# A change to a kernel

A Trainium2 kernel in Tile. Each change is traced through the code before it is run; then its result is given, and at the end why.

## The inputs

From the reference program:

~~~python
D_MODEL = 1024
BATCH = 1
SEQ = 512
DEPTH = 1
CTX_LEN = 256
GRID_W = 64
CHUNK = 64
N_DIR = 2
GLA_HEADS = 4
GLA_DK = 64
GLA_DV = 128
GLA_RANK = 16
GLA_TAU = 16.0
GLA_QK = GLA_HEADS * GLA_DK
GLA_V = GLA_HEADS * GLA_DV
GDN_HEADS = 4
GDN_DK = 128
GDN_DV = 128
GDN_QK = GDN_HEADS * GDN_DK
GDN_V = GDN_HEADS * GDN_DV
CONV_K = 3
CONV_CH = 2 * GDN_QK + GDN_V
EPS = 1e-6
SPLIT_SIZES = (GLA_QK, GLA_QK, GLA_V, GLA_V, N_DIR * GLA_RANK,
               GDN_QK, GDN_QK, GDN_V, GDN_V, N_DIR * GDN_HEADS, N_DIR * GDN_HEADS,
               2 * D_MODEL)
D_IN = sum(SPLIT_SIZES)
DEPTH_2 = 2
HEAD_DIM = 64
NSA_HEADS = 4
NSA_KV_HEADS = 1
CMP_LEN = 32
CMP_STRIDE = 16
CMP_HIDDEN = 128
SEL_BLOCK = 64
SEL_TOP = 16
NSA_WINDOW = 512
MLA_HEADS = 4
MLA_Q_RANK = 256
MLA_KV_RANK = 128
MLA_NOPE = 64
MLA_ROPE = 32
MLA_V = 64
ROPE_THETA = 10000.0
SWA_HEADS = 8
SWA_KV_HEADS = 1
SWA_WINDOW = 128
REL_BUCKETS = 32
REL_MAX_DIST = 512
N_BIAS_HEADS = NSA_HEADS + SWA_HEADS
NEG = -1e30
def setup_inputs(seed=0):
    out = dict(first_inputs(seed))
    for name, value in second_inputs(seed + 1).items():
        if name != "x":
            out[name + "_2"] = value
    return out
def setup_inputs(seed=0):
    import zlib
    import numpy as np
    out = dict(_drawn_inputs(seed))
    spreads = {}
    factors = {'c_ctx': 2.693,
     'gla_ub': 5.999,
     'gla_onorm': 4.464,
     'gdn_onorm': 4.427,
     'b_gate': 4.251,
     'mla_q_norm_2': 3.016,
     'swa_sinks_2': 6.147}
    for name, (base, spread) in spreads.items():
        noise = np.random.default_rng([zlib.crc32(name.encode()), seed]).standard_normal(out[name].shape)
        drawn = base * np.exp(spread * noise) if base else spread * noise
        out[name] = __import__('jax').numpy.asarray(drawn.astype(out[name].dtype))
    for name, factor in factors.items():
        out[name] = (out[name] * factor).astype(out[name].dtype)
    return out
~~~

## The kernel

This version passes the check below. Parts that the changes do not touch are left out, as marked.

~~~python
import math
from contextlib import ExitStack
from itertools import zip_longest
import numpy as np
import concourse.bass as bass
import concourse.tile as tile
from concourse import mybir
F32 = mybir.dt.float32
F32R = mybir.dt.float32r
I32 = mybir.dt.int32
AF = mybir.ActivationFunctionType
ALU = mybir.AluOpType
AX = mybir.AxisListType
PSUM = bass.MemoryType.PSUM
DRAM = bass.MemoryType.DRAM
P = 128
D = 1024
KT = D // P
T = 512
TC = 256
TA = T + TC
NT = T // P
NTC = TC // P
EPS = 1e-6
NEG = -1e30
X0 = TC
def const_tables():
    c = {}
    s, t = np.arange(P)[:, None], np.arange(64)[None, :]
    m = s % 64
    c["mx_f"] = np.where(t < m, 0.0, -NEG)
    c["mx_b"] = np.where(t > m, 0.0, -NEG)
    c["mn_f"] = np.where(m <= t, 0.0, NEG)
    c["mn_b"] = np.where(m >= t, 0.0, NEG)
    t = np.arange(P)[None, :]
    c["lev"] = (s // 64 == t // 64) & (s // 32 != t // 32)
    c["blk4"] = s // 32 == np.arange(4)[None]
    c["blk2"] = m // 32 == np.arange(2)[None]
    return {k: np.ascontiguousarray(v, np.float32) for k, v in c.items()}
def const_tables_gla():
    c = {}
    s, t = np.arange(P)[:, None], np.arange(P)[None, :]
    c["diag2"] = 2.0 * np.eye(P)
    for m in (64, 32, 16, 8, 4, 2, 1):
        c[f"gl{m}"] = (s // (2 * m) == t // (2 * m)) & (s // m != t // m)
    return {k: np.ascontiguousarray(v, np.float32) for k, v in c.items()}
def const_tables_tri():
    c = {}
    s, t = np.arange(P)[:, None], np.arange(P)[None, :]
    same = s // 64 == t // 64
    c["tri_f"] = same & (s <= t)
    c["tri_b"] = same & (s >= t)
    c["tri_a"] = same
    return {k: np.ascontiguousarray(v, np.float32) for k, v in c.items()}
def t5_bucket(d):
    d = np.maximum(d, 0)
    large = 16 + (np.log(np.maximum(d, 1).astype(np.float32) / np.float32(16))
                  / np.float32(math.log(512 / 16)) * np.float32(16)).astype(np.int32)
    return np.where(d < 16, d, np.minimum(large, 31))
def const_tables_2():
    c = {}
    for name, top, window in (("hot", 511, T), ("hots", 255, P)):
        y = np.arange(top + P + 1)
        dist = top - y
        ok = (dist >= 0) & (dist < window)
        a = np.zeros((P, y.size))
        a[t5_bucket(dist), y] = ok
        a[32] = np.where(ok, 0.0, NEG)
        c[name] = a
    hot = {k: np.ascontiguousarray(v, np.float32) for k, v in c.items()}
    c = {}
    i = np.arange(P)
    c["causal"] = np.concatenate([np.zeros((P, T - P)), np.where(i[None] <= i[:, None], 0.0, NEG)], axis=1)
    c["late"] = np.repeat((i >= 31)[:, None].astype(float), 4, 1)
    inv = np.float32(10000.0) ** (-np.arange(16, dtype=np.float32) / np.float32(16))
    ang = inv[:, None] * np.arange(T, dtype=np.float32)[None]
    rope = np.zeros((P, T))
    rope[64:80] = rope[80:96] = np.cos(ang)
    rope[96:112] = -np.sin(ang)
    rope[112:128] = np.sin(ang)
    c["rope"] = rope
    return {k: np.ascontiguousarray(v, np.float32) for k, v in c.items()}, hot
def packed(tables):
    at, n = {}, 0
    for name, v in tables.items():
        at[name] = (n, v.shape[1])
        n += v.shape[1]
    return at, n
TABLES = (const_tables(), *const_tables_2(), const_tables_gla(), const_tables_tri())
BANKS = {"mm": "A", "sm": "EBB", "cm0": "AC", "cm1": "A", "tr": "D", "f": "B", "b": "C", "o": "D", "g": "E",
         "st": "BBCCDE", "s": "B", "ot": "C", "oo": "DE", "nv": "A", "nk": "A", "nc": "B", "nq": "A", "ng": "A", "lq": "A", "lk": "A", "gb": "AABBCCDE", "sq": "A", "mp": "AABC", "gp": "A", "lx": "AE", "ly": "B", "gt": "B", "fa": "A", "fb": "A", "fc": "A", "mt": "D", "ga": "A", "ro": "AABBCCDE"}
class K:
    def __init__(self, tc, ins, ctx, dbg=None):
        self.tc, self.nc, self.ins, self.ctx = tc, tc.nc, ins, ctx
        self.dbg = dbg or (lambda *a: None)
        self.n = 0
        self.flip = 0
        self.tables = {}
        self.turn = {}
    def pool(self, name, bufs=1, space=None, stack=None, side=None):
        kw = {} if space is None else {"space": space}
        if side:
            kw["side"] = side
        return (stack or self.ctx).enter_context(self.tc.tile_pool(name=name, bufs=bufs, **kw))
    def t(self, pool, shape, dt=F32, tag=None, bufs=None):
        self.n += 1
        kw = {} if bufs is None else {"bufs": bufs}
        return pool.tile(list(shape), dt, tag=tag or f"t{self.n}", name=f"{tag or 't'}_{self.n}", **kw)
    def one(self, stack, shape, dt=F32, side=None):
        self.n += 1
        return self.t(self.pool(f"p{self.n}", stack=stack, side=side), shape, dt)
    def ps(self, name="sm"):
        self.turn[name] = self.turn.get(name, -1) + 1
        tags = BANKS[name]
        tag = tags[self.turn[name] % len(tags)]
        return self.t(self.psum, [P, 512], F32, tag=tag, bufs=1 + (tag in "ABC"))
    def load_tables(self, which, stack=None, side=None, rows=P, t=None):
        at, n = packed(TABLES[which])
        if t is None:
            t = self.t(self.pool(f"tables{which}", stack=stack, side=side), [P, n], F32)
        self.nc.sync.dma_start(t[:rows], self.ins[f"const{which}"][:rows])
        self.tables.update({name: t[:, a:a + m] for name, (a, m) in at.items()})
    def const(self, name):
        return self.tables[name]
def mm(k, out, lhsT, rhs, start=True, stop=True, **kw):
    return k.nc.tensor.matmul(out, lhsT, rhs, start=start, stop=stop, **kw)
def tr(k, out, in_):
    return k.nc.tensor.transpose(out, in_, k.ident[:in_.shape[0], :in_.shape[0]])
def flat(ap):
    names = " ".join(f"d{i}" for i in range(len(ap.shape)))
    return ap.rearrange(f"{names} -> ({names})") if len(ap.shape) > 1 else ap
def bc(ap, shape):
    return ap.to_broadcast(shape)
def split(k, raw, hi, lo):
    k.nc.scalar.copy(hi, raw)
    k.flip += 1
    eng = k.nc.gpsimd if k.flip % 2 else k.nc.vector
    eng.tensor_tensor(lo, raw, hi.bitcast(F32), op=ALU.subtract)
class Weights:
    def __init__(self, k, src, pieces, kt=KT, width=P):
        w = src.rearrange("(kt p) n -> p kt n", p=P)
        self.per = max(1, 512 // width)
        self.tiles = []
        gaps, at0 = [], 0
        for at, n in sorted((at, n) for _, n, at in pieces) + [(width, 0)]:
            if at > at0:
                gaps.append((at0, at))
            at0 = at + n
        for k0 in range(0, kt, self.per):
            n = min(self.per, kt - k0)
            raw, hi, lo = (k.t(k.wpool, [P, n, width], dt, tag=tag, bufs=k.w_bufs)
                           for tag, dt in (("wraw", F32), ("whi", F32R), ("wlo", F32R)))
            for g0, g1 in gaps:
                k.nc.gpsimd.memset(raw[:, :, g0:g1], 0.0)
            for col, m, at in pieces:
                k.nc.sync.dma_start(raw[:, :, at:at + m], w[:, k0:k0 + n, col:col + m])
            split(k, raw, hi, lo)
            self.tiles.append((hi, lo))
    def __call__(self, kt, c0, n):
        return [x[:, kt % self.per, c0:c0 + n] for x in self.tiles[kt // self.per]]
def three(k, out, a, b, first, last):
    (ahi, alo), (bhi, blo) = a, b
    mm(k, out, ahi, bhi, start=first, stop=False)
    mm(k, out, ahi, blo, start=False, stop=False)
    mm(k, out, alo, bhi, start=False, stop=last)
def project(k, w, h, n=T, c0=0, tag="mm", step=T):
    ps = k.ps(tag)
    m = h[0].shape[1]
    for a in range(0, n, step):
        b = min(a + step, n)
        for kt in range(m):
            three(k, ps[:, a:b], w(kt, c0, P), [x[:, kt, a:b] for x in h], kt == 0, kt == m - 1)
    return ps[:, :n]
def by_tokens(k, w, h, tt, n, ps=None, kts=range(KT)):
    ps = k.ps("mm") if ps is None else ps
    for kt in kts:
        three(k, ps[:, :n], [x[:, kt, tt * P:tt * P + P] for x in h], w(kt, 0, n), kt == 0, kt == KT - 1)
    return ps[:, :n]
def power(k, out, x, scale, eps):
    nc = k.nc
    nc.vector.tensor_scalar(out, x, scale, eps, op0=ALU.mult, op1=ALU.add)
    nc.gpsimd.tensor_tensor(out, out, k.mhalf[:out.shape[0], :out.shape[1]], op=ALU.pow)
def rms_rows(k, pool, x, n, tag):
    nc = k.nc
    junk = k.t(pool, [P, n], F32, tag="junk", bufs=2)
    ss = k.t(pool, [P, 1], F32, tag=tag + "ss", bufs=4)
    nc.scalar.activation(junk, x, AF.Square, accum_out=ss)
    r = k.t(pool, [P, 1], F32, tag=tag + "r", bufs=4)
    power(k, r, ss, 1.0 / n, EPS)
    return r
def setup(k):
    nc = k.nc
    k.cpool = k.pool("consts")
    k.dram = k.pool("dram", space=DRAM)
    k.psum = k.pool("psum", space=PSUM)
    k.wpool = k.pool("w")
    k.w_bufs = 4
    k.ident = k.t(k.cpool, [P, P], F32)
    k.mhalf = k.t(k.cpool, [P, 32], F32)
    nc.vector.memset(k.mhalf, -0.5)
    k.ones = k.t(k.cpool, [P, P], F32)
    nc.vector.memset(k.ones, 1.0)
def load_vectors(k, stack):
    nc, ins, pool = k.nc, k.ins, k.cpool
    first = [("c", "c", 8), ("c_ctx", "c_ctx", 8)]
# ... lines 206 to 209 left out
    k.vec = {}
# ... lines 211 to 213 left out
        st = k.t(tmp, [P, P])
# ... lines 215 to 220 left out
        ps = k.ps("st")
# ... lines 222 to 232 left out
def modulate(k, hx, hc, lhs, tab, tri, room):
    nc, ins = k.nc, k.ins
    V, A, G = nc.vector, nc.scalar, nc.gpsimd
# ... lines 236 to 256 left out
        for kt in range(KT):
# ... lines 258 to 270 left out
                ps = k.ps("st")
# ... lines 272 to 276 left out
        ps = k.ps("st")
# ... lines 278 to 287 left out
        for v, src, (hi, lo) in ((1, cT, hc), (0, xT, hx)):
# ... lines 289 to 293 left out
def silu2(k, out, x, tmp=None):
    tmp = out if tmp is None else tmp
    k.nc.scalar.activation(tmp, x, AF.Tanh, scale=0.5)
    k.nc.vector.scalar_tensor_tensor(out, tmp, 1.0, x, op0=ALU.add, op1=ALU.mult)
def first_block(k, es):
    spill = {n: k.t(k.dram, [m, P, T], F32) for n, m in (("ma", 8), ("bg", 4), ("mb", 8))}
    spill["gt"] = k.t(k.dram, [2, 512], F32)
    win = k.ins["w_in"][0]
    with ExitStack() as e0:
        rq = k.t(k.cpool, [P, NT, 4], F32)
        op = k.pool("o", stack=e0, side="right")
        with ExitStack() as e1:
            hx = [k.one(e1, [P, KT, T], F32R) for _ in range(2)]
            big = k.pool("fb", stack=e1)
            tab = k.t(big, [P, packed(TABLES[0])[1]])
            s = {"kn": k.t(big, [P, 6, 4, P], F32), "v": k.t(big, [P, 6, 4, P], F32),
                 "kc": k.t(big, [P, 4, TC], F32), "kq": k.t(big, [P, 4, 8, P], F32), "rq": rq}
            oa = k.t(op, [P, NT, 4, P], F32, tag="o", bufs=1)
            with ExitStack() as e2:
                hc = [k.one(e2, [P, KT, TC], F32R) for _ in range(2)]
                tri = k.one(e2, [P, 3 * P])
                lhs = k.t(big, [P, KT, 2], F32)
                modulate(k, hx, hc, lhs, tab, tri, [s[n] for n in ("kn", "v", "kq")])
                with ExitStack() as e3:
                    bias_rows(k, e3)
                k.dbg("hx_hi", hx[0].bitcast(F32))
                k.dbg("hx_lo", hx[1].bitcast(F32))
                cp = k.pool("conv", stack=e2)
                with ExitStack() as e3:
                    k.load_tables(3, e3, side="right")
                    lp = k.pool("gla", stack=e3, side="right")
                    gates = small_block(k, big, lp, win, hx, hc)
                    gla(k, lp, win, hx, hc, gates, oa, 0)
                    convs(k, cp, win, hx, hc, 0, s)
                    gla(k, lp, win, hx, hc, gates, oa, 1)
                    k.dbg("oa", oa)
                convs(k, cp, win, hx, hc, 1, s)
            gp = k.pool("gdnp", stack=e1, side="right")
            gc = k.pool("gdnc", stack=e1, side="right")
            fp = k.pool("fill", stack=e1)
            ya = [k.one(e1, [P, 4, T], F32R) for _ in range(2)]
            gla_out(k, fp, win, hx, oa, ya)
            ob = k.t(op, [P, NT, 4, P], F32, tag="o", bufs=1)
            units = [gdn_prepare(k, gp, gc, gates, pp, s) for pp in range(2)]
            for pp in [0, 1, 0, 1, 0, 1]:
                ready = next(units[pp])
                if ready:
                    units[pp] = ready
            gdn_chains(k, gp, gc, gates, s, units, ob)
            fillers(k, fp, win, hx, lhs, ya, spill)
            k.dbg("rq", rq)
            k.dbg("ob", ob)
        x = k.t(k.pool("x", stack=es), [P, NT, D], F32)
        k.lpool = k.pool("layer", stack=es)
        k.nc.sync.dma_start(x, k.ins["x"][0].rearrange("(t p) d -> p t d", p=P))
        merge(k, ob, rq, spill, x)
    return x
def residual_gate(k, pool, lhs, spill):
    nc = k.nc
    ps = k.ps("mm")
    for kt in range(KT):
        for j in range(2):
            w = k.t(k.wpool, [P, 512], F32, tag="wraw", bufs=k.w_bufs)
            nc.sync.dma_start(w, k.ins["w_mod"][0, kt * P:(kt + 1) * P, 2 * D + 512 * j:2 * D + 512 * j + 512])
            mm(k, ps[32 * j:32 * j + 2], lhs[:, kt], w, kt == 0, kt == KT - 1)
    y = k.t(pool, [P, T], F32, tag="fill", bufs=2)
    for j in range(2):
        nc.vector.tensor_copy(y[32 * j:32 * j + 1], ps[32 * j:32 * j + 1])
        nc.sync.dma_start(spill["gt"][j:j + 1], y[32 * j:32 * j + 1])
def fillers(k, pool, win, hx, lhs, ya, spill):
    nc = k.nc
    for b in range(4):
        y = k.t(pool, [P, T], F32, tag="fill", bufs=2)
        silu2(k, y, project(k, Weights(k, win, [(3104 + P * b, P, 0)]), hx, T, tag='fa', step=256))
        nc.sync.dma_start(spill["bg"][b], y)
    for b in range(16):
        if b == 12:
            residual_gate(k, pool, lhs, spill)
        y = k.t(pool, [P, T], F32, tag="fill", bufs=2)
        ps = project(k, Weights(k, win, [(3632 + P * b, P, 0)]), hx, T, tag='fb', step=256)
        nc.scalar.activation(y, ps, AF.Tanh, bias=k.bgate2[:, b:b + 1], scale=0.5)
        if b < 8:
            if b % 2 == 0:
                w = Weights(k, k.ins["w_gla_out"][0], [(P * b, 256, 0)], kt=4, width=256)
            ps = project(k, w, ya, T, b % 2 * P, tag='fc', step=256)
            nc.vector.scalar_tensor_tensor(y, y, 1.0, ps, op0=ALU.add, op1=ALU.mult)
            nc.sync.dma_start(spill["ma"][b], y)
        else:
            nc.sync.dma_start(spill["mb"][b - 8], y)
def rows_out(k, mT, src, done):
    for c in range(0, D, 256):
        w = Weights(k, src, [(c, 256, 0)], width=256)
        ps = [k.ps("ro")[:, :256] for _ in range(NT)]
        for kt in (range(8),):
            for tt in range(NT):
                by_tokens(k, w, mT, tt, 256, ps[tt], kt)
        for tt in range(NT):
            done(tt, c, ps[tt])
def merge(k, ob, rq, spill, x):
    nc, ins = k.nc, k.ins
    V, A, G = nc.vector, nc.scalar, nc.gpsimd
    with ExitStack() as es:
        yb = [k.one(es, [P, 4, T], F32R) for _ in range(2)]
        mT = [k.one(es, [P, KT, T], F32R) for _ in range(2)]
        gt, bm, fg = (k.one(es, [P, D]) for _ in range(3))
        pool = k.pool("merge", stack=es)
        for pp in range(2):
            heads = slice(2 * pp, 2 * pp + 2)
            ss = k.t(pool, [P, NT, 2], F32, tag="oss", bufs=2)
            r2 = k.t(pool, [P, NT, 2], F32, tag="or2", bufs=2)
            rf = rq[:, :, heads]
            for i in range(8):
                junk = k.t(pool, [P, P], F32, tag="bjunk", bufs=2)
                A.activation(junk, ob[:, i // 2, 2 * pp + i % 2], AF.Square, accum_out=ss[:, i // 2, i % 2:i % 2 + 1])
            V.tensor_tensor(r2, rf, rf, op=ALU.mult)
            V.tensor_tensor(ss, ss, r2, op=ALU.mult)
            power(k, ss.rearrange("p t h -> p (t h)"), ss.rearrange("p t h -> p (t h)"), 1.0 / P, EPS)
            V.tensor_tensor(ss, ss, rf, op=ALU.mult)
            V.tensor_tensor(ob[:, :, heads], ob[:, :, heads], bc(ss[:, :, :, None], [P, NT, 2, P]), op=ALU.mult)
            for h in (2 * pp, 2 * pp + 1):
                y = k.t(pool, [P, T], F32, tag="y", bufs=3)
                nc.sync.dma_start(y, spill["bg"][h])
                ps = k.ps("mt")
                for i in range(NT):
                    tr(k, ps[:, i * P:(i + 1) * P], ob[:, i, h])
                y4, p4 = (a.rearrange("p (i u j) -> p i u j", u=2, j=64) for a in (y, ps))
                for u in range(2):
                    V.scalar_tensor_tensor(y4[:, :, u], p4[:, :, 1 - u], k.vec["gdn_onorm"][:, 0:1], y4[:, :, u],
                                           op0=ALU.mult, op1=ALU.mult)
                split(k, y, yb[0][:, h], yb[1][:, h])
        nc.sync.dma_start(gt, flat(spill["gt"]).partition_broadcast(P))
        nc.sync.dma_start(bm, ins["b_mod"][0, 2 * D:].partition_broadcast(P))
        nc.sync.dma_start(fg, ins["final_g"].partition_broadcast(P))
        V.tensor_tensor(gt, gt, bm, op=ALU.add)
        V.tensor_scalar(gt, gt, 0.25, None, op0=ALU.mult)
        for b2 in range(4):
            w = Weights(k, ins["w_gdn_out"][0], [(256 * b2, 256, 0)], kt=4, width=256)
            for u in range(2):
                b = 2 * b2 + u
                g, m = (k.t(pool, [P, T], F32, tag=tag, bufs=3) for tag in "gm")
                nc.sync.dma_start(g, spill["mb"][b])
                nc.sync.dma_start(m, spill["ma"][b])
                ps = project(k, w, yb, T, u * P, tag='mp')
                V.scalar_tensor_tensor(g, g, 1.0, ps, op0=ALU.add, op1=ALU.mult)
                G.tensor_tensor(m, m, g, op=ALU.add)
                split(k, m, mT[0][:, b], mT[1][:, b])
        sq = k.t(pool, [P, NT, 4], F32)
        def done(tt, c, ps):
            t = k.t(pool, [P, 256], F32, tag="rt", bufs=2)
            V.tensor_tensor(t, ps, gt[:, c:c + 256], op=ALU.mult)
            xs = x[:, tt, c:c + 256]
            (V if c == D - 256 else G).tensor_tensor(xs, xs, t, op=ALU.add)
            A.activation(t, xs, AF.Square, accum_out=sq[:, tt, c // 256:c // 256 + 1])
            if c == D - 256:
                r = k.t(pool, [P, 1], F32, tag="mr", bufs=4)
                V.tensor_reduce(r, sq[:, tt], op=ALU.add, axis=AX.X)
                power(k, r, r, 1.0 / D, EPS)
                V.scalar_tensor_tensor(x[:, tt], x[:, tt], r, fg, op0=ALU.mult, op1=ALU.mult)
        rows_out(k, mT, ins["w_o"][0], done)
def gla_out(k, pool, win, hx, oa, ya):
    nc = k.nc
    V, A, G = nc.vector, nc.scalar, nc.gpsimd
    junk = k.t(pool, [P, T], F32, tag="fill", bufs=2)[:, :P]
    ss = k.t(pool, [P, 16], F32)
    for i in range(16):
        A.activation(junk, oa[:, i // 4, i % 4], AF.Square, accum_out=ss[:, i:i + 1])
# ... lines 460 to 465 left out
        ps = k.ps("gt")
# ... lines 467 to 470 left out
def softplus_tail(k, u, e):
    nc = k.nc
    for a, b in zip(u, e):
        nc.vector.scalar_tensor_tensor(b, a, -1.0, a, op0=ALU.mult, op1=ALU.max)
    for b in e:
        nc.scalar.activation(b, b, AF.Exp, scale=-1.0)
    for b in e:
        nc.scalar.activation(b, b, AF.Ln, bias=1.0)
def small_block(k, pool, lpool, win, hx, hc):
    nc, ins = k.nc, k.ins
    V, A, G = nc.vector, nc.scalar, nc.gpsimd
# ... lines 482 to 497 left out
    ps = k.ps()
# ... lines 499 to 503 left out
    V.tensor_scalar(beta, beta, 0.5, 0.5, op0=ALU.mult, op1=ALU.add)
# ... lines 505 to 509 left out
    V.scalar_tensor_tensor(u, u, 0.0, e, op0=ALU.max, op1=ALU.add)
# ... lines 511 to 515 left out
    ps = k.ps()
# ... lines 517 to 529 left out
    V.tensor_tensor(ekl, tot, gam, op=ALU.subtract)
    V.tensor_scalar(ekl, ekl, 0.0, None, op0=ALU.min)
# ... lines 532 to 547 left out
        ps = k.ps()
# ... lines 549 to 555 left out
def gla(k, pool, win, hx, hc, g, oa, b):
    nc, ins = k.nc, k.ins
    V, A, G = nc.vector, nc.scalar, nc.gpsimd
# ... lines 559 to 569 left out
        V.scalar_tensor_tensor(gg[d], gg[d], 0.0, cum[d], op0=ALU.min, op1=ALU.subtract)
# ... lines 571 to 574 left out
    G.tensor_tensor(cum[1], cum[1], gg[1], op=ALU.subtract)
# ... lines 576 to 584 left out
    A.activation(qT, project(k, w, hx, T, tag='ga'), AF.Copy, scale=0.125)
# ... lines 586 to 589 left out
        A.copy(v[:, t].rearrange("p h e -> p (h e)"), by_tokens(k, w, h, tt, 256, k.ps('ga')[:, :256]))
# ... lines 591 to 600 left out
        G.tensor_tensor(e, e, kT, op=ALU.mult)
# ... lines 602 to 613 left out
    st = k.t(pool, [P, NT, 2, P], F32, tag="ast", bufs=1)
# ... lines 615 to 683 left out
        ps = k.ps()
# ... lines 685 to 689 left out
def conv_block(k, pool, win, hx, hc, blk, y, out, bank):
    nc = k.nc
    V, A, G = nc.vector, nc.scalar, nc.gpsimd
# ... lines 693 to 712 left out
    ps = project(k, w, hx, T, tag=bank, step=256).rearrange("p (r c) -> p r c", c=64)
    A.copy(pad[:, 1:9, 1:65], ps)
    def tap(j):
        return pad[:, j // 3:j // 3 + 8, j % 3:j % 3 + 64], k.conv[:, j, blk:blk + 1]
    acc = y[:, -T:].rearrange("p (r c) -> p r c", c=64)
    part = k.t(pool, [P, T], F32, tag="th", bufs=1).rearrange("p (r c) -> p r c", c=64)
    A.activation(acc, ps, AF.Copy, scale=tap(4)[1])
# ... lines 720 to 732 left out
        V.scalar_tensor_tensor(acc, src, c, acc, op0=ALU.mult, op1=ALU.add)
    V.tensor_tensor(acc, acc, part, op=ALU.add)
# ... lines 735 to 738 left out
def by_tile(ap):
    return ap.rearrange("p (t a) (b j) -> p t (a b) j", a=2, b=2)
def convs(k, pool, win, hx, hc, pp, s):
    nc = k.nc
    V, A, G = nc.vector, nc.scalar, nc.gpsimd
    kn, v, kc, kq, rq = (s[n] for n in ("kn", "v", "kc", "kq", "rq"))
    for hd in (2 * pp, 2 * pp + 1):
        y = k.t(pool, [P, TA], F32, tag="y", bufs=2)
        conv_block(k, pool, win, hx, hc, 4 + hd, y, None, f"cm{pp}")
        rk = k.t(pool, [P, 6], F32, tag="rk", bufs=2)
        for a, n in ((0, 2), (2, 4)):
            ps = k.ps("tr")
            for t in range(n):
                tr(k, ps[:, t * P:(t + 1) * P], y[:, (a + t) * P:(a + t + 1) * P])
            for t in range(n):
                junk = k.t(pool, [P, P], F32, tag="sq", bufs=1)
                A.activation(junk, ps[:, t * P:(t + 1) * P], AF.Square, accum_out=rk[:, a + t:a + t + 1])
            power(k, rk[:, a:a + n], rk[:, a:a + n], 1.0, 4 * EPS)
            V.tensor_tensor(kn[:, a:a + n, hd], ps[:, :n * P].rearrange("p (t d) -> p t d", d=P),
                            bc(rk[:, a:a + n, None], [P, n, P]), op=ALU.mult)
            ps = k.ps("tr")
            for t in range(n):
                tr(k, ps[:, t * P:(t + 1) * P], kn[:, a + t, hd])
            if a:
                A.copy(by_tile(kq[:, hd])[:, :, 0:4:3],
                       ps.rearrange("p (t u j) -> p t u j", u=2, j=64))
            else:
                A.copy(kc[:, hd], ps[:, :n * P])
    for hd in (2 * pp, 2 * pp + 1):
        y = k.t(pool, [P, TA], F32, tag="y", bufs=2)
        conv_block(k, pool, win, hx, hc, 8 + hd, y, None, f"cm{pp}")
        for a, n in ((0, 2), (2, 4)):
            ps = k.ps("tr")
            for t in range(n):
                tr(k, ps[:, t * P:(t + 1) * P], y[:, (a + t) * P:(a + t + 1) * P])
            A.activation(v[:, a:a + n, hd], ps[:, :n * P].rearrange("p (t d) -> p t d", d=P), AF.Copy, scale=0.5)
    for hd in (2 * pp, 2 * pp + 1):
        y = k.t(pool, [P, TA], F32, tag="y", bufs=2)
        q = by_tile(kq[:, hd])[:, :, 1:3].rearrange("p t u j -> p t (u j)")
        conv_block(k, pool, win, hx, None, hd, y[:, :T], q, f"cm{pp}")
        ps = k.ps("tr")
        for t in range(NT):
            sq = k.t(pool, [P, P], F32, tag="sq", bufs=1)
            A.activation(sq, q[:, t], AF.Square)
            mm(k, ps[:, t:t + 1], sq, k.ones[:, 0:1])
        r = k.t(pool, [P, NT], F32, tag="rqh", bufs=2)
        power(k, r, ps[:, :NT], 1.0, 4 * EPS)
        for u in range(2):
            G.tensor_scalar(rq[64 - 64 * u:128 - 64 * u, :, hd], r[64 * u:64 * u + 64], 128.0 ** -0.5, 0.0,
                            op0=ALU.mult, op1=ALU.add)
def gdn_prepare(k, pool, late, g, pp, s):
    nc = k.nc
    V, A, G = nc.vector, nc.scalar, nc.gpsimd
    kc, kq = s["kc"], s["kq"]
    tags = ('g', 'f', 'b') if pp == 0 else ('tr', 'g')
    at = [0]
    def ps_(early=False):
        at[0] += 1
        return k.ps(tags[0] if early else tags[at[0] % len(tags)])
    def part(u):
        return slice(64 * u, 64 * u + 64)
    hv = "p (h t j) -> p h t j"
    KK = k.t(pool, [P, 2, 6, 64], F32, tag="KK", bufs=1)
    KQ = k.t(pool, [P, 2, 4, 64], F32, tag="KQ", bufs=1)
    ps = ps_(True)
    pv = ps[:, :256].rearrange(hv, h=2, t=2)
    for h in range(2):
        for c in range(4):
            kk = kc[:, 2 * pp + h, 64 * c:64 * c + 64]
            mm(k, pv[part(c % 2), h, c // 2], kk, kk)
    A.copy(KK[:, :, :2], pv)
    for tp in range(2):
        ps = ps_(True)
# ... lines 812 to 817 left out
        for u in range(2):
            A.copy(KK[part(u), :, 2 + 2 * tp:4 + 2 * tp], pv[part(u), :, :, 64 * u:64 * u + 64])
            V.tensor_copy(KQ[part(u), :, 2 * tp:2 * tp + 2], pv[part(u), :, :, 64 - 64 * u:128 - 64 * u])
    AT = k.t(pool, [P, 2, 2, 4, 64], F32, tag="AT", bufs=2)
    Ls = []
    lraw = k.t(k.dram, [2, P, 768], F32, tag="lraw", bufs=2)
    def each(name, d):
        return bc(g[name][:, :, 4 * d + 2 * pp:4 * d + 2 * pp + 2].rearrange("p t h -> p h t")[:, :, :, None],
                  [P, 2, 6, 64])
    for d in range(2):
        row = k.t(pool, [P, 2, 6, 64], F32, tag="row", bufs=2)
        for u in range(2):
            nc.sync.dma_start(row[part(u)].rearrange("p h t j -> p (h t j)"),
                              flat(g["rows"][u, 4 * d + 2 * pp:4 * d + 2 * pp + 2]).partition_broadcast(64))
        V.tensor_tensor(row, row, each("gam", d), op=ALU.subtract)
        L = k.t(pool, [P, 2, 6, 64], F32, tag="L", bufs=4)
        V.tensor_tensor(L.rearrange("p h t j -> p (h t) j"), row.rearrange("p h t j -> p (h t) j"),
                        bc(k.const("mx_" + "fb"[d])[:, None], [P, 12, 64]), op=ALU.max)
        A.activation(L, L, AF.Exp, scale=-1.0)
        G.tensor_tensor(L, L, each("beta", d), op=ALU.mult)
        V.tensor_tensor(L, L, KK, op=ALU.mult)
# ... lines 839 to 844 left out
    N = 112
    lt = k.t(pool, [N, 32, 32], F32, tag="lt", bufs=1)
    X = k.t(pool, [N, 32, 32], F32, tag="X", bufs=1)
# ... lines 848 to 883 left out
    TT = k.t(pool, [P, 2, 2, 6, 64], F32, tag="TT", bufs=2)
    for d in range(2):
        G.tensor_tensor(TT[:, d].rearrange("p h t (b j) -> p (h t) b j", b=2),
                        bc(cmp[1][:, d, :, None, :], [P, 12, 2, 32]),
                        bc(k.const("blk2")[:, None, :, None], [P, 12, 2, 32]), op=ALU.mult)
    for tp in range(3):
        ts = slice(2 * tp, 2 * tp + 2)
        for d in range(2):
            Tm, B = (z.rearrange("p (a b) -> p a b", b=P)
                     for z in k.t(late, [P, 2, 512], F32, tag="TmB", bufs=2).rearrange("p a b -> a p b"))
            for h in range(2):
                G.tensor_tensor(Tm[:, 2 * h:2 * h + 2].rearrange("p t (q j) -> p t q j", q=4),
                                bc(cmp[0][:, d, 6 * h + 2 * tp:6 * h + 2 * tp + 2, None, :], [P, 2, 4, 32]),
                                bc(k.const("blk4")[:, None, :, None], [P, 2, 4, 32]), op=ALU.mult)
                V.tensor_tensor(B[:, 2 * h:2 * h + 2].rearrange("p t (u j) -> p t u j", u=2),
                                bc(Ls[d][:, h, ts, None, :], [P, 2, 2, 64]),
                                bc(k.const("lev").rearrange("p (u j) -> p u j", u=2)[:, None], [P, 2, 2, 64]),
                                op=ALU.mult)
            yps = ps_()[:, :256].rearrange("p (n j) -> p n j", j=64)
            for n in range(4):
                mm(k, yps[:, n], B[:, n], TT[:, d, n // 2, 2 * tp + n % 2])
            Y = k.t(late, [P, 4, 64], F32, tag="Y", bufs=2)
            A.copy(Y, yps)
            d2 = ps_()[:, :256].rearrange("p (n j) -> p n j", j=64)
            for n in range(4):
                mm(k, d2[:, n], Tm[:, n], Y[:, n])
            V.tensor_tensor(TT[:, d, :, ts], TT[:, d, :, ts], d2.rearrange("p (h t) j -> p h t j", h=2),
                            op=ALU.subtract)
            bt = g["beta"][:, ts, 4 * d + 2 * pp:4 * d + 2 * pp + 2].rearrange("p t h -> p h t")
            G.tensor_tensor(TT[:, d, :, ts], TT[:, d, :, ts], bc(bt[:, :, :, None], [P, 2, 2, 64]), op=ALU.mult)
    k.dbg(f"TT{pp}", TT)
    yield TT, AT
def gdn_chains(k, early, pool, g, s, units, ob):
    nc = k.nc
    V, A, G = nc.vector, nc.scalar, nc.gpsimd
    kn, v, kc, kq = (s[n] for n in ("kn", "v", "kc", "kq"))
    order = {"f": list(range(12)), "b": [3, 2, 1, 0] + list(range(11, 3, -1))}
    state = {}
    turn = {(0, name): [k.t(pool, [P, 2, P], F32) for _ in range(2)] for name in "fb"}
    kk, kv = (k.t(early, [P, n, 2, P], F32, tag=tag, bufs=1) for n, tag in ((3, "KK"), (2, "KQ")))
    turn[1, "f"] = [kk[:, 0], kk[:, 1]]
    turn[1, "b"] = [kv[:, 0], kv[:, 1]]
    def two(ps):
        return ps[:, :2 * P].rearrange("p (h e) -> p h e", h=2)
    def chunk(pp, step, d, name):
        TT, AT = units[pp]
        heads = slice(2 * pp, 2 * pp + 2)
        c = order[name][step]
        tl, u = c // 2, c % 2
        xi = tl - 2
        part = slice(64 * u, 64 * u + 64)
        qpart = slice(64 - 64 * u, 128 - 64 * u)
        hh = slice(4 * d + 2 * pp, 4 * d + 2 * pp + 2)
        r, vn = (k.t(pool, [P, 2, P], F32, tag=f"{tag}{pp}{name}", bufs=1) for tag in "rv")
        Sn = turn[pp, name][step % 2]
        if step > 0:
            S = state[pp, name]
            if step < 11:
                G.tensor_tensor(Sn, S, bc(g["egl"][:, u, tl, hh, None], [P, 2, P]), op=ALU.mult)
            ps = two(k.ps(name))
            for h in range(2):
# ... lines 945 to 966 left out
        ps = two(k.ps(name))
# ... lines 968 to 995 left out
        for _ in zip_longest(*(chunk(pp, step - 4 * pp, d, name) for pp in range(2) for d, name in enumerate("fb")
                               if 0 <= step - 4 * pp < 12)):
            pass
def second_block(k, x, out):
    with ExitStack() as es:
        k.load_tables(1, es)
        bias, sbias = load_bias(k, k.pool("bias", stack=es))
        pool = k.pool("b2", stack=es)
        for l in range(2):
            layer(k, pool, l, x, bias, sbias, out if l == 1 else None)
            k.dbg(f"x{l}", x)
def bias_rows(k, es):
    nc, ins = k.nc, k.ins
    tp = k.pool("biast", stack=es)
    k.load_tables(2, es, rows=33)
    rb = k.t(tp, [12, 32], F32)
    nc.scalar.dma_start(rb, ins["rel_bias_2"])
    lhs = k.t(tp, [33, 12], F32)
    nc.vector.memset(lhs, 1.0)
    ps = k.ps()
# ... lines 1016 to 1020 left out
        row = k.t(tp, [8, T + P], F32)
# ... lines 1022 to 1032 left out
def load_bias(k, pool):
    out = []
    for many, nh, width in k.bias_dram:
        t = k.t(pool, [P, nh, width], F32)
        k.nc.sync.dma_start(t, bass.AP(tensor=many.tensor, offset=many.offset + P - 1,
                                       ap=[[width + P - 1, P], [P * (width + P), nh], [1, width]]))
        out.append(t)
    return out
# ... lines 1041 to 1043 left out
    ss = k.t(k.lpool, [P, 1], F32, tag="ss", bufs=4)
# ... lines 1045 to 1048 left out
        ps = k.ps("ot")
        for j in range(4):
            tr(k, ps[:, j * P:(j + 1) * P], xn[:, (a + j) * P:(a + j + 1) * P])
        ps = ps.rearrange("p (j t) -> p j t", t=P)
        hi, lo = (d[:, a:a + 4, tt * P:(tt + 1) * P] for d in dst)
        nc.scalar.copy(hi, ps)
        nc.vector.tensor_tensor(lo, ps, hi.bitcast(F32), op=ALU.subtract)
def layer(k, pool, l, x, bias, sbias, out):
    nc, ins = k.nc, k.ins
    V, A, G = nc.vector, nc.scalar, nc.gpsimd
    win = ins["w_in_2"][l]
    def parts():
        return [k.t(k.lpool, [P, KT, T], F32R, tag=f"h{u}", bufs=1) for u in range(2)]
# ... lines 1062 to 1077 left out
    sq = k.t(pool, [P, NT, 4], F32, tag="osq", bufs=1)
    def done(tt, c, ps):
        V.tensor_tensor(u[tt][:, c:c + 256], ps, gs[1][:, c:c + 256], op=ALU.mult)
        junk = k.t(pool, [P, 256], F32, tag="cjunk", bufs=1)
        A.activation(junk, ps, AF.Square, accum_out=sq[:, tt, c // 256:c // 256 + 1])
        if c == D - 256:
            ss = k.t(pool, [P, 1], F32, tag="ss", bufs=4)
            V.tensor_reduce(ss, sq[:, tt], op=ALU.add, axis=AX.X)
            power(k, ss, ss, 1.0 / D, 4 * EPS)
            V.scalar_tensor_tensor(x[:, tt], u[tt], ss, x[:, tt], op0=ALU.mult, op1=ALU.add)
            if out is not None:
                nc.sync.dma_start(out[tt * P:(tt + 1) * P], x[:, tt])
    rows_out(k, mT, ins["w_out_2"][l], done)
def rotated(k, pool, ps):
    V = k.nc.vector
    rope = k.const("rope")
    a, b = (k.t(pool, [P, T], F32, tag="w2k", bufs=2)[:96] for _ in range(2))
    V.tensor_tensor(a[64:], ps[64:96], rope[64:96], op=ALU.mult)
    V.tensor_tensor(b[64:], ps[96:], rope[96:], op=ALU.mult)
    V.tensor_tensor(a[64:], a[64:], b[64:], op=ALU.add)
    return a
def compress(k, pool, l, kv):
    nc, ins = k.nc, k.ins
    V, A, G = nc.vector, nc.scalar, nc.gpsimd
    pos = k.t(pool, [32, P], F32, tag="pos", bufs=1)
    nc.scalar.dma_start(pos, flat(ins["cmp_pos_2"][l]).rearrange("(r p) -> r p", p=P))
    ps = k.ps("ot")
# ... lines 1105 to 1131 left out
        ps = k.ps("ot")
# ... lines 1133 to 1137 left out
    ps = k.ps("s")
# ... lines 1139 to 1141 left out
    ps = k.ps("s")
# ... lines 1143 to 1145 left out
def gate_block(k, win, h, blk, mix):
    w = Weights(k, win, [(1708 + P * blk, P, 0)])
    silu2(k, mix[blk], project(k, w, h, tag='gb'))
def gated(k, blk, o, mix):
    k.nc.vector.tensor_tensor(mix[blk], mix[blk], o, op=ALU.mult)
def stacked(k, dst, ps, u, scale):
    a, b = (slice(64 * v, 64 * v + 64) for v in (u, 1 - u))
    k.nc.scalar.activation(dst[a], ps[a], AF.Copy, scale=scale)
    k.nc.vector.scalar_tensor_tensor(dst[b], ps[a], scale, dst[a].bitcast(F32), op0=ALU.mult, op1=ALU.subtract)
def doubled(k, hi, lo, ps, u):
    a, b = (slice(64 * v, 64 * v + 64) for v in (u, 1 - u))
    for c in (a, b):
        k.nc.scalar.copy(hi[c], ps[a])
    for c in (a, b):
        k.nc.vector.tensor_tensor(lo[c], ps[a], hi[a].bitcast(F32), op=ALU.subtract)
def scores(k, pool, pairs, mask, scale, first, acc):
    n = pairs[0][1].shape[1]
    ps = k.ps("s")
    for j, (qT, kT) in enumerate(pairs):
        mm(k, ps[:, :n], qT, kT, j == 0, j == len(pairs) - 1)
    X = k.t(pool, [P, T], F32, tag="X", bufs=6)
    k.nc.vector.tensor_tensor_reduce(X[:, :n], ps[:, :n], mask, scale=-scale, scalar=first, op0=ALU.add,
                                     op1=ALU.min, accum_out=acc)
    return X[:, :n]
def soft(k, X, acc, total):
    k.nc.scalar.activation(X, X, AF.Exp, bias=acc, scale=-1.0, accum_out=total)
def values(k, pool, o, X, norm, v, first, last):
    k.nc.vector.tensor_scalar(X, X, norm, None, op0=ALU.mult)
    n = X.shape[1] // P
    ps = k.ps("ot")
    for j in range(n):
        tr(k, ps[:, j * P:(j + 1) * P], X[:, j * P:(j + 1) * P])
    pt = k.t(pool, [P, T], F32, tag="pt", bufs=3)
    k.nc.scalar.copy(pt[:, :n * P], ps[:, :n * P])
    for j in range(n):
        mm(k, o, v(j), pt[:, j * P:(j + 1) * P], first and j == 0, last and j == n - 1)
def nsa(k, pool, l, win, h, bias, mix):
    nc, ins = k.nc, k.ins
    V, A, G = nc.vector, nc.scalar, nc.gpsimd
# ... lines 1185 to 1187 left out
        A.copy(v[:, tt], by_tokens(k, w, h, tt, 256, k.ps('nv')[:, :256]))
    k.ckv = v[:, :, P:]
    ps = project(k, Weights(k, win, [(384, 64, 0), (512, 64, 64)]), h, tag='nk')
# ... lines 1191 to 1196 left out
        ps = project(k, Weights(k, win, [(P * b, P, 0)]), h, tag='nq')
# ... lines 1198 to 1201 left out
    ps = k.ps("ot")
# ... lines 1203 to 1209 left out
    V.tensor_scalar(gate, gate, 0.5, 0.5, op0=ALU.mult, op1=ALU.add)
    for b in range(2):
        gate_block(k, win, h, b, mix)
        o = k.ps("oo")
        for i in range(NT):
# ... lines 1215 to 1217 left out
            for u in range(2):
# ... lines 1219 to 1224 left out
                X = k.t(pool, [P, 32], F32, tag="Xc", bufs=3)[:, :n]
# ... lines 1226 to 1237 left out
                    V.tensor_tensor(sm[:, 0:1], sm[:, 0:1], k.const("late")[:, :1], op=ALU.mult)
                oo = o[64 * u:64 * u + 64, qs]
                V.tensor_scalar(X, X, sm[:, 0:1], None, op0=ALU.mult)
                ps = k.ps("ot")
# ... lines 1242 to 1249 left out
def latent(k, pool, l, win, h, mix):
    nc, ins = k.nc, k.ins
    V, A, G = nc.vector, nc.scalar, nc.gpsimd
# ... lines 1253 to 1257 left out
        A.copy(cq[:, tt], by_tokens(k, w, h, tt, 256, k.ps('lq')[:, :256]))
# ... lines 1259 to 1267 left out
        ps = k.ps("ot")
# ... lines 1269 to 1280 left out
    ps = project(k, Weights(k, win, [(1580, 64, 0), (1036, 32, 64), (1052, 16, 96), (1036, 16, 112)]), h, tag='lk')
# ... lines 1282 to 1285 left out
    for b in range(2):
        o = k.ps("oo")
# ... lines 1288 to 1291 left out
            ps = k.ps("lx")
# ... lines 1293 to 1295 left out
            ps = k.ps("lx")
# ... lines 1297 to 1302 left out
        ps = k.ps("ly")
# ... lines 1304 to 1307 left out
        for i in range(NT):
            qs = slice(i * P, (i + 1) * P)
            for u in range(2):
                mx = k.t(pool, [P, 1], F32, tag="mx", bufs=4)
                sm = k.t(pool, [P, 1], F32, tag="sum", bufs=4)
                X = scores(k, pool, [(qf[:, u, qs], kf[:, u, :(i + 1) * P])],
# ... lines 1314 to 1318 left out
def sliding(k, pool, l, win, h, sbias, mix):
    nc, ins = k.nc, k.ins
    V, A, G = nc.vector, nc.scalar, nc.gpsimd
# ... lines 1322 to 1324 left out
    for b in range(4):
        o = k.ps("oo")
        q = k.t(pool, [P, 2, T], F32R, tag="sq", bufs=1)
        ps = project(k, Weights(k, win, [(1068 + P * b, P, 0)]), h, tag='sq')
# ... lines 1329 to 1331 left out
        for i in range(NT):
# ... lines 1333 to 1338 left out
            for u in range(2):
# ... lines 1340 to 1342 left out
                X = scores(k, pool, [(q[:, u, qs], k.ck[0][:, ks]), (q[hs, u, qs], k.ck[1][hs, ks])],
# ... lines 1344 to 1354 left out
_NAMES = ['x', 'c', 'ctx', 'c_ctx', 'w_mod', 'b_mod', 'norm_g', 'w_in', 'gla_up', 'gla_ub', 'gla_onorm',
# ... lines 1356 to 1358 left out
def extra_inputs():
    c = {f"const{i}": np.concatenate(list(t.values()), axis=1) for i, t in enumerate(TABLES)}
    return {"ident": np.eye(P, dtype=np.float32), **c}
def body(tc, ins, out, dbg=None):
    with ExitStack() as es:
        k = K(tc, ins, es, dbg)
        setup(k)
        x = first_block(k, es)
        k.dbg("xf", x)
        second_block(k, x, out)
def kernel(**inputs):
# ... lines 1370 to 1374 left out
    ins = {n: nc.dram_tensor(n, a.shape, mybir.dt.from_np(a.dtype), kind="ExternalInput").ap()
           for n, a in arrays.items()}
    out = nc.dram_tensor("out", (1, T, D), F32, kind="ExternalOutput").ap()
# ... lines 1378 to 1382 left out
~~~

## The check

Each version is built for the chip and then run in the instruction-level simulator with its race detector on. The run must end, and the outputs must be finite and agree with the reference within bounds. A version can fail by a data race, a semaphore race, a deadlock, NaN or inf, wrong values, a read of memory that it has not written, or a refusal by the build. The simulator fills memory that was never written with NaN and refuses most reads of bytes that still belong to an earlier tile. Tile gives a tile its slot at its first write; tiles of one tag take their slots in the order in which the code first writes them, while other ready work may be reordered; a deadlock over slots is found when the kernel is built. The race detector takes semaphore waits and drains, with what follows from them, as order. Queue order serves between TensorE's matmuls and transposes, except in the row-tile case below; on another engine it does not order a compute instruction's write after an earlier compute instruction's read, whatever the distance. It also counts as data races, when nothing orders them, two engines on one PSUM bank and 32-partition quadrant, reads included; two matmuls from different row tiles of one tiling mode into one bank and quadrant; and two Pool instructions in which different Q7 cores both read or both write the same 16 partitions, the cores being counted from each operand's start partition. A wait on an engine's compute instruction covers its earlier compute instructions. Most reads of SBUF or PSUM bytes last written under another tensor's name are refused, padding included.

## Change 1, to the kernel above

~~~diff
--- before.py
+++ after.py
@@ -88,7 +88,7 @@
     return at, n
 TABLES = (const_tables(), *const_tables_2(), const_tables_gla(), const_tables_tri())
 BANKS = {"mm": "A", "sm": "EBB", "cm0": "AC", "cm1": "A", "tr": "D", "f": "B", "b": "C", "o": "D", "g": "E",
-         "st": "BBCCDE", "s": "B", "ot": "C", "oo": "DE", "nv": "A", "nk": "A", "nc": "B", "nq": "A", "ng": "A", "lq": "A", "lk": "A", "gb": "AABBCCDE", "sq": "A", "mp": "AABC", "gp": "A", "lx": "AE", "ly": "B", "gt": "B", "fa": "A", "fb": "A", "fc": "A", "mt": "D", "ga": "A", "ro": "AABBCCDE"}
+         "st": "BBCCDE", "s": "B", "ot": "C", "oo": "DE", "nv": "A", "nk": "A", "nc": "B", "nq": "A", "ng": "A", "lq": "A", "lk": "A", "gb": "AABBCCDE", "sq": "A", "mp": "AABC", "gp": "A", "lx": "AE", "ly": "B", "gt": "B", "fa": "A", "fb": "A", "fc": "A", "mt": "E", "ga": "A", "ro": "AABBCCDE"}
 class K:
     def __init__(self, tc, ins, ctx, dbg=None):
         self.tc, self.nc, self.ins, self.ctx = tc, tc.nc, ins, ctx
@@ -165,11 +165,12 @@
     mm(k, out, alo, bhi, start=False, stop=last)
 def project(k, w, h, n=T, c0=0, tag="mm", step=T):
     ps = k.ps(tag)
-    m = h[0].shape[1]
+    h = [x if isinstance(x, list) else [x[:, kt] for kt in range(x.shape[1])] for x in h]
+    m = len(h[0])
     for a in range(0, n, step):
         b = min(a + step, n)
         for kt in range(m):
-            three(k, ps[:, a:b], w(kt, c0, P), [x[:, kt, a:b] for x in h], kt == 0, kt == m - 1)
+            three(k, ps[:, a:b], w(kt, c0, P), [x[kt][:, a:b] for x in h], kt == 0, kt == m - 1)
     return ps[:, :n]
 def by_tokens(k, w, h, tt, n, ps=None, kts=range(KT)):
     ps = k.ps("mm") if ps is None else ps
@@ -328,7 +329,7 @@
                     gla(k, lp, win, hx, hc, gates, oa, 1)
                     k.dbg("oa", oa)
                 convs(k, cp, win, hx, hc, 1, s)
-            gp = k.pool("gdnp", stack=e1, side="right")
+            gp = k.pool("gdnp", stack=e0, side="right")
             gc = k.pool("gdnc", stack=e1, side="right")
             fp = k.pool("fill", stack=e1)
             ya = [k.one(e1, [P, 4, T], F32R) for _ in range(2)]
@@ -339,14 +340,15 @@
                 ready = next(units[pp])
                 if ready:
                     units[pp] = ready
-            gdn_chains(k, gp, gc, gates, s, units, ob)
+            gdn_chains(k, gc, gates, s, units, ob)
+            yb = gdn_gated(k, gp, gc, ob, rq, spill)
             fillers(k, fp, win, hx, lhs, ya, spill)
             k.dbg("rq", rq)
             k.dbg("ob", ob)
         x = k.t(k.pool("x", stack=es), [P, NT, D], F32)
         k.lpool = k.pool("layer", stack=es)
         k.nc.sync.dma_start(x, k.ins["x"][0].rearrange("(t p) d -> p t d", p=P))
-        merge(k, ob, rq, spill, x)
+        merge(k, yb, spill, x)
     return x
 def residual_gate(k, pool, lhs, spill):
     nc = k.nc
@@ -389,42 +391,47 @@
                 by_tokens(k, w, mT, tt, 256, ps[tt], kt)
         for tt in range(NT):
             done(tt, c, ps[tt])
-def merge(k, ob, rq, spill, x):
+def gdn_gated(k, pool, small, ob, rq, spill):
+    nc = k.nc
+    V, A, G = nc.vector, nc.scalar, nc.gpsimd
+    hi = [k.t(pool, [P, 768], F32R, tag="L", bufs=4)[:, :T] for _ in range(4)]
+    lo = [t[:, T * u:T * u + T] for t in (k.t(pool, [P, D], F32R, tag=tag, bufs=1) for tag in ("lt", "X")) for u in range(2)]
+    for pp in range(2):
+        heads = slice(2 * pp, 2 * pp + 2)
+        ss, r2 = (k.t(small, [P, NT, 2], F32, tag=tag, bufs=2) for tag in ("oss", "or2"))
+        rf = rq[:, :, heads]
+        V.tensor_tensor(r2, rf, rf, op=ALU.mult)
+        for i in (1, 2, 0, 3):
+            for h in range(2):
+                junk = k.t(small, [P, 256], F32, tag="Y", bufs=2)[:, :P]
+                A.activation(junk, ob[:, i, 2 * pp + h], AF.Square, accum_out=ss[:, i, h:h + 1])
+        V.tensor_tensor(ss, ss, r2, op=ALU.mult)
+        power(k, ss.rearrange("p t h -> p (t h)"), ss.rearrange("p t h -> p (t h)"), 1.0 / P, EPS)
+        V.tensor_tensor(ss, ss, rf, op=ALU.mult)
+        V.tensor_tensor(ob[:, :, heads], ob[:, :, heads], bc(ss[:, :, :, None], [P, NT, 2, P]), op=ALU.mult)
+        for h in (2 * pp, 2 * pp + 1):
+            y = k.t(pool, [P, 768], F32, tag="row", bufs=2)[:, :T]
+            nc.sync.dma_start(y, spill["bg"][h])
+            ps = k.ps("mt")
+            for i in range(NT):
+                tr(k, ps[:, i * P:(i + 1) * P], ob[:, i, h])
+            y4, p4 = (a.rearrange("p (i u j) -> p i u j", u=2, j=64) for a in (y, ps))
+            for u in range(2):
+                V.scalar_tensor_tensor(y4[:, :, u], p4[:, :, 1 - u], k.vec["gdn_onorm"][:, 0:1], y4[:, :, u],
+                                       op0=ALU.mult, op1=ALU.mult)
+            split(k, y, hi[h], lo[h])
+    return hi, lo
+def merge(k, yb, spill, x):
     nc, ins = k.nc, k.ins
     V, A, G = nc.vector, nc.scalar, nc.gpsimd
     with ExitStack() as es:
-        yb = [k.one(es, [P, 4, T], F32R) for _ in range(2)]
         mT = [k.one(es, [P, KT, T], F32R) for _ in range(2)]
-        gt, bm, fg = (k.one(es, [P, D]) for _ in range(3))
+        gt, fg = (k.one(es, [P, D]) for _ in range(2))
         pool = k.pool("merge", stack=es)
-        for pp in range(2):
-            heads = slice(2 * pp, 2 * pp + 2)
-            ss = k.t(pool, [P, NT, 2], F32, tag="oss", bufs=2)
-            r2 = k.t(pool, [P, NT, 2], F32, tag="or2", bufs=2)
-            rf = rq[:, :, heads]
-            for i in range(8):
-                junk = k.t(pool, [P, P], F32, tag="bjunk", bufs=2)
-                A.activation(junk, ob[:, i // 2, 2 * pp + i % 2], AF.Square, accum_out=ss[:, i // 2, i % 2:i % 2 + 1])
-            V.tensor_tensor(r2, rf, rf, op=ALU.mult)
-            V.tensor_tensor(ss, ss, r2, op=ALU.mult)
-            power(k, ss.rearrange("p t h -> p (t h)"), ss.rearrange("p t h -> p (t h)"), 1.0 / P, EPS)
-            V.tensor_tensor(ss, ss, rf, op=ALU.mult)
-            V.tensor_tensor(ob[:, :, heads], ob[:, :, heads], bc(ss[:, :, :, None], [P, NT, 2, P]), op=ALU.mult)
-            for h in (2 * pp, 2 * pp + 1):
-                y = k.t(pool, [P, T], F32, tag="y", bufs=3)
-                nc.sync.dma_start(y, spill["bg"][h])
-                ps = k.ps("mt")
-                for i in range(NT):
-                    tr(k, ps[:, i * P:(i + 1) * P], ob[:, i, h])
-                y4, p4 = (a.rearrange("p (i u j) -> p i u j", u=2, j=64) for a in (y, ps))
-                for u in range(2):
-                    V.scalar_tensor_tensor(y4[:, :, u], p4[:, :, 1 - u], k.vec["gdn_onorm"][:, 0:1], y4[:, :, u],
-                                           op0=ALU.mult, op1=ALU.mult)
-                split(k, y, yb[0][:, h], yb[1][:, h])
         nc.sync.dma_start(gt, flat(spill["gt"]).partition_broadcast(P))
-        nc.sync.dma_start(bm, ins["b_mod"][0, 2 * D:].partition_broadcast(P))
+        nc.sync.dma_start(fg, ins["b_mod"][0, 2 * D:].partition_broadcast(P))
+        V.tensor_tensor(gt, gt, fg, op=ALU.add)
         nc.sync.dma_start(fg, ins["final_g"].partition_broadcast(P))
-        V.tensor_tensor(gt, gt, bm, op=ALU.add)
         V.tensor_scalar(gt, gt, 0.25, None, op0=ALU.mult)
         for b2 in range(4):
             w = Weights(k, ins["w_gdn_out"][0], [(256 * b2, 256, 0)], kt=4, width=256)
@@ -798,8 +805,8 @@
     def part(u):
         return slice(64 * u, 64 * u + 64)
     hv = "p (h t j) -> p h t j"
-    KK = k.t(pool, [P, 2, 6, 64], F32, tag="KK", bufs=1)
-    KQ = k.t(pool, [P, 2, 4, 64], F32, tag="KQ", bufs=1)
+    KK = k.t(late, [P, 2, 6, 64], F32, tag="KK", bufs=1)
+    KQ = k.t(late, [P, 2, 4, 64], F32, tag="KQ", bufs=1)
     ps = ps_(True)
     pv = ps[:, :256].rearrange(hv, h=2, t=2)
     for h in range(2):
@@ -913,14 +920,14 @@
             G.tensor_tensor(TT[:, d, :, ts], TT[:, d, :, ts], bc(bt[:, :, :, None], [P, 2, 2, 64]), op=ALU.mult)
     k.dbg(f"TT{pp}", TT)
     yield TT, AT
-def gdn_chains(k, early, pool, g, s, units, ob):
+def gdn_chains(k, pool, g, s, units, ob):
     nc = k.nc
     V, A, G = nc.vector, nc.scalar, nc.gpsimd
     kn, v, kc, kq = (s[n] for n in ("kn", "v", "kc", "kq"))
     order = {"f": list(range(12)), "b": [3, 2, 1, 0] + list(range(11, 3, -1))}
     state = {}
     turn = {(0, name): [k.t(pool, [P, 2, P], F32) for _ in range(2)] for name in "fb"}
-    kk, kv = (k.t(early, [P, n, 2, P], F32, tag=tag, bufs=1) for n, tag in ((3, "KK"), (2, "KQ")))
+    kk, kv = (k.t(pool, [P, n, 2, P], F32, tag=tag, bufs=1) for n, tag in ((3, "KK"), (2, "KQ")))
     turn[1, "f"] = [kk[:, 0], kk[:, 1]]
     turn[1, "b"] = [kv[:, 0], kv[:, 1]]
     def two(ps):
~~~

### Trace

1. The hunks in order.
- `BANKS`: `"mt"` moves from PSUM tag D to tag E, both `bufs=1`.
- `project`: `h` may be a list of per-kt tiles; the index becomes `x[kt][:, a:b]`.
- `first_block`: pool `gdnp` moves from stack `e1` to `e0`; `gdn_chains` loses `gp`; `gdn_gated` is called between `gdn_chains` and `fillers`; `merge` takes `yb`.
- `gdn_gated`: the gating loop taken out of `merge`. `hi` uses tag L, `lo` tags lt and X, `y` tag row (all in `gp`); `ss`, `r2` and `junk` (tag Y) are in `gc`. It reads `ob`, `rq`, `spill["bg"]`.
- `merge`: `yb` and `bm` tiles are dropped; `fg` is loaded twice.
- `gdn_prepare`: `KK`, `KQ` move to pool `late` (`gc`).
- `gdn_chains`: `kk`, `kv` move to `gc` under tags KK, KQ.

2. Does `project` still address the same bytes? For a tile such as `hx[0]` of shape [P, 8, 512], `isinstance(x, list)` is false, so `x[kt]` is `x[:, kt]` of shape [P, 512], and `[:, a:b]` equals the old `x[:, kt, a:b]`. `m = len(h[0])` is 8, or 4 for `ya`. For `yb = (hi, lo)`, both are lists of four [P, 512] F32R views, `m` is 4, matching `kt=4` of the `w_gdn_out` weights. The operands keep dtype and start partition 0.

3. The moved read. `gdn_gated` holds `nc.sync.dma_start(y, spill["bg"][h])`. Who writes `spill["bg"]` before it? The tile comes from `spill = {n: k.t(k.dram, [m, P, T], F32) ...}`, shape [4, 128, 512] in DRAM, with no initial fill. The printed writer is in `fillers`: `nc.sync.dma_start(spill["bg"][b], y)` for b = 0 to 3. The name `spill` is passed only to `gdn_gated`, `fillers` (with `residual_gate`) and `merge`; `gla_out`, `gdn_prepare` and `gdn_chains` do not receive it, so no left-out line of theirs can write it.

4. Order of the two in the traced program. Before the change: `fillers(...)` then `merge(...)`, so the write of `bg[h]` came before its read, a read-after-write. After the change the lines stand as `yb = gdn_gated(k, gp, gc, ob, rq, spill)` and then `fillers(k, fp, win, hx, lhs, ya, spill)`. `gdn_gated` has no `yield`, so its body is traced in full at the call. The sequence of accesses on `bg` is: read h=0, read h=1, read h=2, read h=3, then write b=0 to 3. At the first read no writer has been traced, so there is no producer for it to wait on.

5. Can reordering save it? Dependencies follow the order in which accesses are traced, so the store in `fillers` is a write after the read of the same bytes and, if anything, waits for that read. On such a schedule the load of `bg[0]` takes 128 × 512 × 4 = 262144 bytes of DRAM that nothing has written. The values then flow on: `V.scalar_tensor_tensor(y4[:, :, u], p4[:, :, 1 - u], ..., y4[:, :, u])` multiplies by them, `split(k, y, hi[h], lo[h])` carries them into `yb`, `project(k, w, yb, ...)` into every `mT` block, and `rows_out` into `x`. With NaN fill the whole output is NaN. The first event is the read of unwritten memory itself.

6. Does the slot rule deadlock here? `bg` is read before any write. It is a tile in a DRAM pool, and no other tile competes with it for a slot. The Trainium skill does not say what the builder does with a read that precedes the first write; a refusal or a cycle at build is possible but cannot be shown from the printed lines.

7. Pool stacking. On the right side the order of opening is `o` (e0), then `gdnp` (now e0), then `gdnc` (e1); the `gla` and tables pools of e3 have closed by then. Closing e1 releases `gdnc`; closing e0 releases `gdnp` then `o`. That is last in, first out. `merge` runs inside `with ExitStack() as e0`, so `hi` and `lo` in `gp` are alive when read. `x` and `layer` open on the left after e1 has closed.

8. Tag L, `bufs=4`. `gdn_prepare` takes 2 tiles per `pp`, four in all, 2 × 6 × 64 × 4 = 3072 bytes each; `hi` is [P, 768] × 4 = 3072 bytes. The four `hi` tiles need all four slots until `merge`. The last printed read of `Ls[d]` is the `B` product in the `tp` loop, traced before `gdn_chains`, so the slots free without depending on `hi`. Only columns 0 to 511 are written and read. Lines 839 to 844 and 848 to 883 are left out.

9. Tags lt and X, `bufs=1`. Old tiles are [112, 32, 32], 4096 bytes a partition; new ones [P, 1024] F32R, 4096 bytes. `lo[0]`, `lo[1]` are the halves of lt, `lo[2]`, `lo[3]` of X, each written by `split` before `merge` reads it. The X tag of `scores` lives in pool `b2`, a different pool. `bufs` agrees with the earlier use.

10. Tags row and Y. `y` is 3072 bytes, equal to `row`, two slots for four heads; head 2 waits for `split` of head 0, which needs only earlier work. `junk` under Y is 256 × 4 = 1024 bytes, equal to [P, 4, 64]. Eight tiles per `pp` rotate through two slots, each written once by ScalarE. `ss[:, i, h]` is written for i in (1, 2, 0, 3) and h in 0, 1: all eight columns, before `V.tensor_tensor(ss, ss, r2)`.

11. PSUM tag E. `"mt"` shares it with `"g"`, `"sm"`, `"st"`. Each `ps` is written by four transposes over columns 0 to 511 and read by two VectorE instructions, then released. `fillers` uses tag A only. Whether `chunk` holds a `"g"` tile is in left-out lines; such a tile is traced earlier and finishes without `gdn_gated`.

12. `fg` in `merge`: load of `b_mod`, read by `V.tensor_tensor(gt, gt, fg, op=ALU.add)`, then the load of `final_g` as a write after that read on the same tile, which Tile orders by a wait. `done` reads the later value. Both sources are 1024 wide. `spill["gt"]`, `"ma"`, `"mb"` are still read after `fillers`.

13. Space. KK and KQ (3072 + 2048 bytes) move between two pools that are open together; `oss` and `or2` add a few padded slots. During `merge`, `gp` stays open, while `yb` (16 KiB), `bm` (4 KiB) and `y` (6 KiB) go, and all e1 pools are already closed. The total cannot be formed from the printed lines.

14. Weighing. The read of `spill["bg"]` ahead of its only writer is certain in the traced order. It is forecast to be reported as a read of never-written memory; NaN in the output ranks second, should the DRAM load be let through; a build refusal or slot deadlock ranks third and rests on nothing printed.

Verdict before the run: it reads memory that it has not written, or goes out of bounds (chance of passing: 3 in 100).

### Result

The version produced NaN or inf.

~~~text
NonfiniteError: t_5_72 has 65536 nan elements, 100%
~~~

## Trying a fix

Steps 3 to 5 found this fault. In `t_5_72`, number 5 fits `bg`, after three constants and `ma`; 65536 is 128 × 512, one head, all NaN. The repair must trace the `bg` stores before `gdn_gated`; splitting that loop out keeps the gating ahead of the other fillers.

~~~diff
--- before.py
+++ after.py
@@ -342,4 +342,5 @@
                     units[pp] = ready
             gdn_chains(k, gc, gates, s, units, ob)
+            gate_fillers(k, fp, win, hx, spill)
             yb = gdn_gated(k, gp, gc, ob, rq, spill)
             fillers(k, fp, win, hx, lhs, ya, spill)
@@ -363,5 +364,5 @@
         nc.vector.tensor_copy(y[32 * j:32 * j + 1], ps[32 * j:32 * j + 1])
         nc.sync.dma_start(spill["gt"][j:j + 1], y[32 * j:32 * j + 1])
-def fillers(k, pool, win, hx, lhs, ya, spill):
+def gate_fillers(k, pool, win, hx, spill):
     nc = k.nc
     for b in range(4):
@@ -369,4 +370,6 @@
         silu2(k, y, project(k, Weights(k, win, [(3104 + P * b, P, 0)]), hx, T, tag='fa', step=256))
         nc.sync.dma_start(spill["bg"][b], y)
+def fillers(k, pool, win, hx, lhs, ya, spill):
+    nc = k.nc
     for b in range(16):
         if b == 12:
~~~

Each load of `bg[h]` now follows the store of the same block in traced order, so it waits for that store. No tile, pool or tag is added, so the space total stays. The gating uses PSUM tag E, the stores' projections tag A, so no new cycle over slots appears. What remains is a fault that the NaN hid later, in the reused L, lt and X slots or in `merge`; nothing printed points to one. Chance of passing: 87 in 100.

The patched version passed the check.

The run confirms that tracing the four stores of `spill["bg"]` ahead of the loads lets the version pass; the patched version was not run on a chip. The patch cures the fault and keeps every hunk of the change. It gives up having the `bg` projections traced after the gating. The call of `gdn_gated` could instead stand below `fillers`, still inside `e1`, which would trace the gating after all the fillers (not run).

## Why change 1 failed

Tile draws dependencies in traced order, so a load waits for a store of the same DRAM bytes only if that store is traced first. Before the change the load stood in `merge`, which is called after `fillers`, so it waited on the store. A chip would be harmed too: the code multiplies whatever those DRAM bytes held into `yb`, and from there into `x` (not run).

The trace in hindsight. The cause was right, the class wrong. Steps 3 and 4 decided it. Step 14 is false in "forecast to be reported as a read of never-written memory": the load was reported as NaN, which step 14 ranked second. Step 5 carried NaN to `x`, but the message names the DRAM tile, so the run stopped earlier. The doubt of step 6 is settled: the build neither refused nor deadlocked. Steps 8 and 11 leaned on left-out lines, and step 13 formed no total. The list in step 11 of what shares tag E is incomplete: `"gb"`, `"oo"`, `"lx"` and `"ro"` reach it too, though they are used in `merge` and the second block, traced after the gating. The patched version keeps the pool and tag moves of steps 7 to 10, the move of `"mt"` to tag E of step 11 and the double load of step 12, and it passed with them together.

To carry over. When a block that reads a DRAM spill tile is moved earlier, or the block that stores it later, find the call that stores that tile and confirm it is still traced first. A load from such an F32 tile before any store shows up here as NaN in the tile, not as a refused read.
